# A change to a kernel

A Trainium2 kernel in raw Bass. Each change is traced through the code before it is run; then its result is given, and at the end why.

## The inputs

From the reference program:

~~~python
D_MODEL = 1024
BATCH = 1
SEQ = 512
DEPTH = 1
CHUNK = 64
Q_BLOCK = 128
N_MEM = 256
MIX_WIDTH = D_MODEL
FOX_WIDTH = MIX_WIDTH // 2
HGRN_WIDTH = MIX_WIDTH - FOX_WIDTH
FOX_HEAD_DIM = 64
FOX_HEADS = FOX_WIDTH // FOX_HEAD_DIM
HGRN_KEY_DIM = 128
HGRN_HEADS = HGRN_WIDTH // HGRN_KEY_DIM
HGRN_VAL_DIM = HGRN_WIDTH // HGRN_HEADS
X_HEADS = 4
X_HEAD_DIM = D_MODEL // X_HEADS
D_FF = 4 * D_MODEL
EPS = 1e-6
SPLITS = (FOX_WIDTH, FOX_WIDTH, FOX_WIDTH, FOX_HEADS, HGRN_WIDTH, HGRN_WIDTH, HGRN_WIDTH, HGRN_WIDTH)
IN_COLS = sum(SPLITS)
CONV_CH = D_MODEL
CONV_K = 31
D_INNER = 2 * D_MODEL
HEAD_DIM = 64
N_HEADS = D_INNER // HEAD_DIM
N_GROUPS = 8
HEADS_PER_GROUP = N_HEADS // N_GROUPS
D_STATE = 128
SSM_CONV_K = 4
XBC_CH = D_INNER + 2 * N_GROUPS * D_STATE
FFN_HIDDEN = ((8 * D_MODEL // 3 + 255) // 256) * 256
RMS_EPS = 1e-6
LN_EPS = 1e-5
OFF_Z = 2 * CONV_CH
OFF_XBC = OFF_Z + D_INNER
OFF_DT = OFF_XBC + XBC_CH
OFF_GATE = OFF_DT + N_HEADS
def setup_inputs(seed=0):
    out = dict(first_inputs(seed))
    for name, value in second_inputs(seed + 1).items():
        if name != "x":
            out[name + "_2"] = value
    return out
def setup_inputs(seed=0):
    import zlib
    import numpy as np
    out = dict(_drawn_inputs(seed))
    spreads = {}
    factors = {'hgrn_lb_logits': 7.492,
     'hgrn_norm_g': 4.696,
     'norm_x_g': 8.0,
     'norm_mem_g': 8.0,
     'gate_b_2': 8.0,
     'glu_b_2': 5.726,
     'conv_dw_b_2': 3.191,
     'conv_ln_b_2': 6.3,
     'conv_pw_b_2': 3.911,
     'ssm_conv_b_2': 2.914,
     'norm_ff_g': 8.0}
    for name, (base, spread) in spreads.items():
        noise = np.random.default_rng([zlib.crc32(name.encode()), seed]).standard_normal(out[name].shape)
        drawn = base * np.exp(spread * noise) if base else spread * noise
        out[name] = jnp.asarray(drawn.astype(out[name].dtype))
    for name, factor in factors.items():
        out[name] = (out[name] * factor).astype(out[name].dtype)
    return out
~~~

## The kernel

This version passes the check below. Parts that the changes do not touch are left out, as marked.

~~~python
from contextlib import ExitStack
import concourse.bass as bass
from concourse import mybir
import numpy as np
P = 128
S = 512
D = 1024
KT = D // P
TT = S // P
NMEM = 256
MT = NMEM // P
EPS = 1e-6
# ... lines 13 to 17 left out
FD = 64
# ... lines 19 to 21 left out
CONV_K = 31
SK = 4
GROUPS = 8
HPG = 4
NSH = GROUPS * HPG
FF2 = 2816
# ... lines 28 to 34 stand in the diff
I32 = mybir.dt.int32
ALU = mybir.AluOpType
ACT = mybir.ActivationFunctionType
AX_X = mybir.AxisListType.X
def stream():
    at, out = {}, []
    def add(name, items):
        at[name] = len(out)
# ... lines 43 to 55 left out
                 [("w1", KT * c + t) for t in range(KT)] + [("w2", t, c) for t in range(KT)]])
    add("dt", [("dt", 0)])
    add("glu", [x for t in range(KT) for x in (("val", t), ("glu", t))])
# ... lines 59 to 65 stand in the diff
    add("gconv", [("gconv", t) for t in range(KT)])
    add("pw", [("pw", t) for t in range(KT)])
    add("w_out2", [("w_out2", t) for t in range(KT)])
    f = 0
    for c, n in enumerate(CHUNK2):
        add(f"gu{c}", [x for t in range(n) for x in (("gate", f + t), ("up", f + t))])
# ... lines 72 to 76 left out
AT, STREAM = stream()
# ... lines 78 to 111 left out
ARENA = 15366
# ... lines 113 to 116 left out
def block_kernel(nc, xT, memT, weights, weights6, vectors, consts, scratch, spill, outT):
    with ExitStack() as ctx:
# ... lines 119 to 121 left out
        def sem(name):
            if name not in sems:
                sems[name] = ctx.enter_context(nc.semaphore(name))
            return sems[name]
# ... lines 126 to 137 left out
        std = sb("std", [P, S])
        sq = sb("sq", [P, 2, S])
        xt = sb("xt", [P, 2, S])
        small = sb("small", [P, 256])
        arena = sb("arena", [P, ARENA])
# ... lines 143 to 145 left out
        def carve(base, at, *shape):
            n = int(np.prod(shape))
            a = base[:, at[0]:at[0] + n]
            at[0] += n
            assert at[0] <= (ARENA if base is arena else 2 * KT * S), at[0]
            if len(shape) == 2:
                return a.rearrange("p (a b) -> p a b", a=shape[0])
            if len(shape) == 3:
                return a.rearrange("p (a b c) -> p a b c", a=shape[0], b=shape[1])
            return a
        bank = [ctx.enter_context(nc.psum_tensor(f"bank{s}", [P, S], F32)) for s in range(4)]
        work = [ctx.enter_context(nc.psum_tensor(f"work{s}", [P, S], F32)) for s in range(4)]
        def V(name, t=0, n=1):
            return vec[:, VOFF[name] + t:VOFF[name] + t + n]
        def C(name, t=0):
            return cst[:, COFF[name] + t * P:COFF[name] + (t + 1) * P]
        ones, ident, tri = C("ones"), C("ident"), C("tri")
# ... lines 163 to 169 left out
        at = [0]
# ... lines 171 to 176 left out
        at = [0]
# ... lines 178 to 180 left out
        at = [r1]
        fPT = carve(arena, at, 2, S)
        at = [r1 + HG * S]
        memk, memv = carve(arena, at, KT * NMEM), carve(arena, at, MT, D)
        at = [r4]
        fS = carve(arena, at, 4, S)
        at = [r1 + 2 * S]
        nfb = carve(arena, at, 2, S)
        at = [0]
        xqf, xP = carve(arena, at, KT * S), carve(arena, at, 4, NMEM)
        at = [r1]
        xPT = carve(arena, at, 2, MT, S)
        at = [0]
        VW = S + CONV_K - 1
        vpad = carve(arena, at, KT, VW)
        r5 = at[0]
        rawp = carve(arena, at, 2, S + SK - 1)
        xf = carve(arena, at, 4, S)
        xdt, xde, btok = carve(arena, at, TT, 2 * P), carve(arena, at, 3, 2 * P), carve(arena, at, 3, P)
        zs2 = carve(arena, at, 2, 2, S)
        cbm, Ab, Mm = carve(arena, at, S), carve(arena, at, 2, S), carve(arena, at, 2, S)
        Ss, acs = carve(arena, at, 3, P), carve(arena, at, S)
        staged = reset
        lev = cst[:, COFF["lev"]:COFF["lev"] + 2 * S]
# ... lines 205 to 211 stand in the diff
        def cv(t):
            return vpad[:, t, 0:S]
# ... lines 214 to 220 stand in the diff
        bank_free = [sem(f"bank_free{s}") for s in range(4)]
        wk_done = [sem(f"wk_done{s}") for s in range(4)]
        wk_free = [sem(f"wk_free{s}") for s in range(4)]
        x_ready, h_upd, sq_done, ssum_rdy = sem("x_ready"), sem("h_upd"), sem("sq_done"), sem("ssum_rdy")
# ... lines 225 to 237 left out
        uses, used = {}, [0] * 4
        def wait_full(eng, key):
            b, n = uses[key]
            eng.wait_ge(wk_done[b], n + 1)
            return work[b]
        def free(ins, key):
            ins.then_inc(wk_free[uses[key][0]], 1)
        def wait_read(eng, key):
            b, n = uses[key]
            eng.wait_ge(wk_free[b], n + 1)
        block = ctx.enter_context(nc.Block())
        @block.tensor
        def _(pe):
            mm, turn = nc.tensor.matmul, nc.tensor.transpose
            def strip(j, X, kts=range(KT), xn=None, i=None, per=4, w=S):
# ... lines 253 to 256 left out
                for n, k in enumerate(kts):
                    if xn is not None:
                        pe.wait_ge(x_ready, val(xn[n] + 1, i, KT))
# ... lines 260 to 262 left out
                    last = mm(bank[s][:, 0:w], lo, tile(X[0], k, w), start=False, stop=(n == len(kts) - 1))
                last.then_inc(strip_done, 1)
            def tiles_from(name, n=KT):
                return [XN[name] + k for k in range(n)]
            def work_bank(key, b):
                uses[key] = (b, used[b])
                if used[b]:
                    pe.wait_ge(wk_free[b], used[b])
                used[b] += 1
                return work[b]
            def norm(k, b=3):
                w = work_bank(("norm", k), b)
                pe.wait_ge(ssum_rdy, k + 1)
                mm(w[:, :], ones, ssum[:, :], start=True, stop=True).then_inc(wk_done[b], 1)
            def turn_tile(key, b, src, n=TT):
                w = work_bank(key, b)
                for c in range(n):
                    last = turn(w[:, c * P:(c + 1) * P], src[:, c * P:(c + 1) * P], ident)
                last.then_inc(wk_done[b], 1)
# ... lines 282 to 298 left out
            for t in range(HG):
                for l in range(LEVELS):
# ... lines 301 to 312 left out
                    for c in range(TT):
                        last = mm(w[:, c * P:(c + 1) * P], a[:, c * P:(c + 1) * P], b[:, c * P:(c + 1) * P],
                                  start=True, stop=True)
                    last.then_inc(wk_done[l % 2], 1)
# ... lines 317 to 321 left out
                for c in range(3):
                    last = mm(w[:, c * P:(c + 1) * P], hkt[:, c, :], hgi[:, c, t * P:(t + 1) * P],
                              start=True, stop=True)
                last.then_inc(wk_done[3], 1)
# ... lines 326 to 328 left out
                for c in range(TT):
                    last = mm(w[:, c * P:(c + 1) * P], hgi[:, c, t * P:(t + 1) * P], hattn[:, c * P:(c + 1) * P],
                              start=True, stop=(c == 0))
                    if c:
                        last = mm(w[:, c * P:(c + 1) * P], hS[:, c - 1, :], hZ[:, 2, c * P:(c + 1) * P],
                                  start=False, stop=True)
                last.then_inc(wk_done[2], 1)
                w = work_bank(("hn", t), 3)
                wait_read(pe, ("ho", t))
                mm(w[:, :], ones, sq[:, t % 2, :], start=True, stop=True).then_inc(wk_done[3], 1)
            def nf(hd):
# ... lines 340 to 342 left out
                mm(w[:, :], ident[0:FH, hd:hd + 1].broadcast_to([FH, P]), fneg[0:FH, :], start=True,
                   stop=True).then_inc(wk_done[2], 1)
            def fox_scores(u):
                hd, i = u // TT, u % TT
# ... lines 347 to 350 left out
                mm(w[:, i * P:(i + 1) * P], ident_bf[:, :], neg_bf[:, :], start=False, stop=True)\
                    .then_inc(wk_done[u % 2], 1)
            def fox_out(u):
                hd, i = u // TT, u % TT
# ... lines 355 to 358 left out
                for c in range(i + 1):
                    last = mm(work[3][po:po + FD, i * P:(i + 1) * P], fv[:, c, hd * FD:(hd + 1) * FD],
                              fPT[:, u % 2, c * P:(c + 1) * P], start=(c == 0), stop=(c == i))
                if u % 8 == 7:
                    last.then_inc(wk_done[3], 1)
# ... lines 364 to 395 left out
            def x_scores(u):
# ... lines 397 to 400 left out
                for c in range(2):
                    k = 2 * a + c
                    last = mm(w[:, 0:NMEM], xqf[:, k * S + i * P:k * S + (i + 1) * P],
                              memk[:, k * NMEM:(k + 1) * NMEM], start=(c == 0), stop=(c == 1))
                last.then_inc(wk_done[u % 2], 1)
            def x_out(k):
# ... lines 407 to 409 left out
                for c in range(MT):
                    last = mm(w[:, :], memv[:, c, k * P:(k + 1) * P], xPT[:, a % 2, c, :],
                              start=(c == 0), stop=(c == MT - 1))
                last.then_inc(wk_done[3], 1)
# ... lines 414 to 445 left out
            w = work_bank("dacs", 2)
            pe.wait_ge(sem("s_acs"), 1)
            for c in range(TT):
                turn(w[:, c * NSH:(c + 1) * NSH], xt[0:NSH, 1, c * P:(c + 1) * P], ident[0:NSH, 0:NSH])
# ... lines 450 to 455 stand in the diff
                    pe.wait_ge(sem("g_xf"), 4 * g + q + 1)
                    turn_tile(("x", g, q), q, x[q])
                pe.wait_ge(sem("g_xf"), 4 * g + 4)
                turn_tile(("b", g), 2, x[2], 3)
                w = work_bank(("cb", g), 3)
                for c in range(TT):
# ... lines 462 to 518 stand in the diff
                    norm(NORM["conv"])
                if n == 5:
# ... lines 521 to 528 left out
            for c, nt in enumerate(CHUNK2):
                if c == 0:
                    for n in range(2 * nt):
                        strip(AT["gu0"] + n, XA, xn=tiles_from("ffn") if n == 0 else None)
# ... lines 533 to 542 left out
        def _(sp):
# ... lines 544 to 565 left out
        def _(pool):
            def low(j):
# ... lines 568 to 616 stand in the diff
                pool.drain().then_inc(h_upd, 1)
            lows(AT["gu0"] + 4, NS)
        @block.scalar
        def _(act):
            act_ = nc.scalar.activation
            def high(j, i=None, per=4):
                act.wait_ge(raw_ready[j % 2], val(16 * (j // 2 + 1), i, 8 * per))
                act_(wh[j % 4][:, :], raw[j % 2][:, :], ACT.Copy)
                act_(wl[j % 4][:, :], raw[j % 2][:, :], ACT.Copy, scale=-1.0).then_inc(w_neg, 1)
            def step(j, i=None, per=4, last=False):
                if j + 4 < NS and not last:
                    act.wait_ge(strip_done, val(j + 1, i, per))
                    high(j + 4, i, per)
            def square(src, t, k, w=S):
                act.wait_ge(h_upd, k + 1)
                act_(sq[:, t % 2, 0:w], src, ACT.Square).then_inc(sq_done, 1)
            def high_tile(src, g, t, k, w=S):
                act.wait_ge(h_upd, k + 1)
                act_(tile(XA[0], t, w), src, ACT.Identity, scale=g).then_inc(hi_done, 1)
                act_(sq[:, t % 2, 0:w], src, ACT.Square).then_inc(sq_done, 1)
# ... lines 637 to 639 left out
            def eps_ap(e):
                return cst[:, COFF["eps"] + (0 if e == EPS else 1):COFF["eps"] + (0 if e == EPS else 1) + 1]
# ... lines 642 to 650 left out
            act_(neg_bf[:, :], C("neg"), ACT.Copy).then_inc(const_rdy, 1)
            root(NORM["in"])
            act.wait_ge(sem("lb_sub"), 1)
            act_(s_tmp[:, 4:12], s_tmp[:, 4:12], ACT.Exp).then_inc(sem("lb_exp"), 1)
# ... lines 655 to 657 left out
            for n in range(3 * HG):
                step(AT["hgrn"] + n)
                t = n % 4
                if n < 4:
                    act.wait_ge(sem("hg_raw"), n + 1)
                    act_(tile(hb, t), tile(hkk, t), ACT.Sigmoid)
                    act_(tile(hkk, t), tile(hkk, t), ACT.Sigmoid, scale=-1.0).then_inc(sem("hg_sig"), 1)
# ... lines 665 to 682 left out
            def level_exps(t, l):
# ... lines 684 to 687 left out
                act_(e[:, :, half:], e[:, :, half:], ACT.Exp).then_inc(sem("h_e"), 1)
            for t in range(HG):
                if t == 0:
                    level_exps(t, 1)
                for l in range(1, LEVELS):
# ... lines 693 to 702 left out
                    if t == 2 and l == 5:
                        act.wait_ge(sem("f_abs"), 1)
                        act_(xt[0:FH, 0, :], xt[0:FH, 0, :], ACT.Exp, scale=-1.0).then_inc(sem("f_exp"), 1)
# ... lines 706 to 709 left out
                act_(hE[:, 0, :], hE[:, 0, :], ACT.Exp).then_inc(sem("h_eb"), 1)
                act.wait_ge(sem("h_z"), 7 * t + LEVELS - 1)
                act_(hE[:, 1, :], tile(hb, t), ACT.Exp).then_inc(sem("h_eb"), 1)
# ... lines 713 to 725 left out
            def nf(hd):
                ps = wait_full(act, ("nf", hd))
# ... lines 728 to 789 left out
            for t in range(KT):
                act.wait_ge(sem("pre_x"), t + 1)
                act_(tile(XA[0], t), xt[:, t % 2, :], ACT.Copy).then_inc(hi_done, 1)
            step(AT["dt"])
            act.wait_ge(sem("s_abs"), 1)
            act_(xt[0:NSH, 0, :], xt[0:NSH, 0, :], ACT.Exp, scale=-1.0)
            act_(s_nea[0:NSH, :], V("a_log")[0:NSH, :], ACT.Exp).then_inc(sem("s_exp"), 1)
            act.wait_ge(sem("s_one"), 1)
            act_(xt[0:NSH, 1, :], xt[0:NSH, 1, :], ACT.Ln).then_inc(sem("s_exp"), 1)
            act.wait_ge(sem("s_acs"), 1)
            act.dma_start(scratch, acs[0:NSH, :]).then_inc(sem("acs_out"), 16)
            for n in range(2 * KT):
                j, t = AT["glu"] + n, n // 2
                step(j)
                if n % 2:
                    if t > 1:
                        act.wait_ge(sem("glu_v"), t - 1)
                    act.wait_ge(strip_done, j + 1)
# ... lines 808 to 817 stand in the diff
                ins.then_inc(bank_free[j % 4], 1)
            def group_in(g, k):
                j = AT["ssd", g, k]
# ... lines 821 to 823 left out
                if k < 4:
# ... lines 825 to 828 left out
                    leave(act_(r[:, SK - 1:], ps[:, :], ACT.Copy), j)
                    act.drain()
                    ct = [2 * g, 2 * g + 1, 16 + g, 24 + g][k]
                    act_(x, r[:, 0:S], ACT.Identity, bias=V("sc_b", ct), scale=V("sc_w", ct * SK))
                    act.drain().then_inc(sem("g_tap"), 1)
                else:
                    if g >= 2:
                        act.wait_ge(x_ready, x_of_group(g - 2) + 2)
                    leave(act_(zs2[:, g % 2, k - 4, :], ps[:, :], ACT.Silu), j)
                    act.drain().then_inc(sem("g_z"), 1)
                if 1 <= k <= 4:
                    act.wait_ge(sem("g_raw"), 4 * g + k)
                    if g >= 2:
                        act.wait_ge(sem("g_y"), 2 * g - 2)
                    act_(xfs[g % 2][k - 1], xt[:, (k - 1) % 2, :], ACT.Silu).then_inc(sem("g_xf"), 1)
# ... lines 844 to 859 stand in the diff
                if q:
# ... lines 861 to 867 stand in the diff
                act.wait_ge(strip_done, j + 1)
                if after:
                    act.wait_ge(*after)
                leave(act_(gates[t], bank[j % 4][:, :], ACT.Sigmoid, bias=V("gate_b", col + t)), j)
            act.wait_ge(sem("acs_out"), 16)
# ... lines 873 to 883 stand in the diff
                            if t:
                                act.wait_ge(sem("out0"), 16 * t)
                            leave(act_(staged, bank[j % 4][:, :], ACT.Copy), j)
                            act.drain().then_inc(sem("staged"), 1)
# ... lines 888 to 904 stand in the diff
                        y_square(g, 0)
                    elif k == 5 and g + 1 < GROUPS:
                        spread(2 * g + 2)
            y_square(GROUPS - 1, 1)
            act.wait_ge(sem("out0"), 16 * KT)
            act.dma_start(acc.rearrange("p (a b) -> p a b", a=KT), spill).then_inc(sem("acc_in"), 16)
            gate("gssm", KT, 6)
            group_root(GROUPS - 1)
            gate("gssm", KT, 7)
# ... lines 914 to 931 left out
            for t in range(KT):
                gate("gconv", 0, t, (sem("acc_g"), KT))
            act.drain().then_inc(sem("gates_s"), 1)
            for t in range(KT):
                step(AT["pw"] + t)
                act.wait_ge(sem("mixed"), t + 1)
                act_(tile(XA[0], t), tile(acc, t), ACT.Copy).then_inc(hi_done, 1)
            for n in range(KT):
# ... lines 940 to 942 left out
                if n == 0:
                    act.wait_ge(x_ready, XN["mix"] + KT)
# ... lines 945 to 953 left out
            for c, nt in enumerate(CHUNK2):
                turns = nt // 2
                with act.Fori(0, turns) as i:
                    for u in range(4):
                        step(AT[f"gu{c}"] + u, i)
                        if u % 2 == 0:
                            act.wait_ge(sem("ff_g"), i * 2 + (k + u // 2 + 1))
                            act_(sq[:, u // 2, :], xt[:, u // 2, :], ACT.Sigmoid).then_inc(sem("ff_s"), 1)
# ... lines 962 to 968 left out
        def _(dve):
            TTop, STT, TS = nc.vector.tensor_tensor, nc.vector.scalar_tensor_tensor, nc.vector.tensor_scalar
# ... lines 971 to 974 left out
            def leave(ins, j):
                ins.then_inc(bank_free[j % 4], 1)
            def split(src, X, k, w=S):
                copy(tile(X[0], k, w), src)
                dve.drain()
                TTop(tile(X[1], k, w), src, tile(X[0], k, w).bitcast(F32), ALU.subtract).then_inc(x_ready, 1)
# ... lines 981 to 987 left out
            def low_tile(src, g, t, name, w=S):
                dve.wait_ge(hi_done, HI[name] + t + 1)
                STT(tile(XA[1], t, w), src, g, tile(XA[0], t, w).bitcast(F32), ALU.mult, ALU.subtract)\
                    .then_inc(x_ready, 1)
# ... lines 992 to 1021 left out
            for n in range(3 * HG):
# ... lines 1023 to 1025 left out
                if 10 <= n <= 11:
                    dve.wait_ge(wk_done[t % 2], uses[("gi", t - 2)][1] + 1)
# ... lines 1028 to 1176 left out
            def fox_logits(u):
                hd, n = u // TT, (u % TT + 1) * P
                if u % TT == 0:
                    wait_read(dve, ("nf", hd))
                ps = wait_full(dve, ("fs", u))
                if u >= 4:
                    dve.wait_ge(wk_done[2], uses[("ft", u - 4)][1] + 1)
# ... lines 1184 to 1187 left out
            def mem_in_strip(n):
# ... lines 1189 to 1192 left out
                else:
                    t = n - KT
                    if t >= 2:
                        dve.wait_ge(wk_done[2], uses[("mv", t - 2)][1] + 1)
# ... lines 1197 to 1204 left out
            def split_work(key, k):
# ... lines 1206 to 1209 left out
                dve.drain().then_inc(x_ready, 1)
# ... lines 1211 to 1244 left out
            for u in range(XH * TT):
# ... lines 1246 to 1249 left out
                if u + 2 < XH * TT:
                    if u > 1:
                        dve.wait_ge(wk_done[2], uses[("xt", u - 2)][1] + 1)
# ... lines 1253 to 1294 left out
            def pre_low(t):
                dve.wait_ge(hi_done, HI["pre"] + t + 1)
                TTop(tile(XA[1], t), xt[:, t % 2, :], tile(XA[0], t).bitcast(F32), ALU.subtract).then_inc(x_ready, 1)
# ... lines 1298 to 1306 left out
            leave(TS(acs[0:NSH, :], ps[0:NSH, :], V("dt_b")[0:NSH, :], None, ALU.add), AT["dt"])
            dve.drain()
            STT(xt[0:NSH, 0, :], acs[0:NSH, :], -1.0, acs[0:NSH, :], ALU.mult, ALU.max)
            dve.drain().then_inc(sem("s_abs"), 1)
            one_plus(NSH, sem("s_exp"), sem("s_one"))
            log_one_plus(NSH, sem("s_exp"))
            STT(xt[0:NSH, 1, :], acs[0:NSH, :], 0.0, xt[0:NSH, 1, :], ALU.max, ALU.add)
            dve.drain()
            TS(acs[0:NSH, :], xt[0:NSH, 1, :], s_nea[0:NSH, :], -1.0, ALU.mult, ALU.mult)
            dve.drain()
# ... lines 1317 to 1335 stand in the diff
                ps = taken(j)
                v = vpad[:, t, CONV_K - 1:]
                leave(STT(v, ps[:, :], V("glu_b", t), sq[:, t % 2, :], ALU.add, ALU.mult), j)
# ... lines 1339 to 1344 stand in the diff
                dve.wait_ge(sem("g_tap"), 4 * g + k + 1)
                for tap in range(1, SK):
                    STT(x, rawp[:, k % 2, tap:tap + S], V("sc_w", ct * SK + tap), x, ALU.mult, ALU.add)
# ... lines 1348 to 1350 left out
            def heads(a):
                return a.rearrange("p c (h v) -> p c h v", h=2)
# ... lines 1353 to 1359 stand in the diff
                              dt.broadcast_to([P, TT, 2, 64]), ALU.mult), ("x", g, q))
                ps = wait_full(dve, ("cb", g))
# ... lines 1362 to 1388 stand in the diff
                free(STT(y, xfs[g % 2][q], V("dskip", 2 * g + q), ps[:, :], ALU.mult, ALU.add), ("y", g, q))
                dve.wait_ge(sem("g_z"), 2 * g + q + 1)
                dve.drain()
# ... lines 1392 to 1404 stand in the diff
                for q in range(2):
                    copy(tile(XB[0], 2 * (g % 4) + q), zs2[:, g % 2, q, :])
                dve.drain()
                for q in range(2):
                    k = 2 * (g % 4) + q
                    TTop(tile(XB[1], k), zs2[:, g % 2, q, :], tile(XB[0], k).bitcast(F32), ALU.subtract)\
                        .then_inc(x_ready, 1)
            ssm_y = std
            for g in range(-1, GROUPS):
                for k in range(6):
                    if g >= 0:
                        if k == 0:
# ... lines 1417 to 1438 stand in the diff
                dve.drain()
                TTop(ssum[:, :], ssum[:, :], cv(n), ALU.add)
# ... lines 1441 to 1471 left out
            for n in range(KT):
                dve.wait_ge(hi_done, HI["conv"] + n + 1)
                TTop(tile(XB[1], n), cv(n), tile(XB[0], n).bitcast(F32), ALU.subtract).then_inc(x_ready, 1)
            dve.wait_ge(sem("gates_s"), 2)
            def mix_low(n):
                dve.wait_ge(hi_done, HI["mix"] + n + 1)
                TTop(tile(XA[1], n), tile(acc, n), tile(XA[0], n).bitcast(F32), ALU.subtract).then_inc(x_ready, 1)
# ... lines 1479 to 1542 left out
def strip_of(w, n, k0=0, kn=KT):
    part = w[k0 * P:(k0 + kn) * P, n * P:(n + 1) * P]
    if part.shape[1] < P:
        part = np.pad(part, ((0, 0), (0, P - part.shape[1])))
# ... lines 1547 to 1551 left out
def lay_out(x):
# ... lines 1553 to 1556 left out
    part = {n: w_in[:, o[i]:o[i + 1]] for i, n in enumerate(["fq", "fk", "fv", "ff", "gq", "gf", "gi", "gg"])}
# ... lines 1558 to 1567 left out
    cols = {"mix_g": g["norm_mix_g"], "mem_g": g["norm_mem_g"], "x_g": g["norm_x_g"], "ff_g": g["norm_ff_g"],
# ... lines 1569 to 1574 left out
    cols = {k: columns(v) for k, v in cols.items()}
# ... lines 1576 to 1593 left out
~~~

## The check

Each version is built for the chip and then run in the instruction-level simulator with its race detector on. The run must end, and the outputs must be finite and agree with the reference within bounds. A version can fail by a data race, a semaphore race, a deadlock, NaN or inf, wrong values, a read of memory that it has not written, or a refusal by the build. The simulator fills memory that was never written with NaN and refuses most reads of bytes that still belong to an earlier tile.

## Change 1, to the kernel above

~~~diff
--- before.py
+++ after.py
@@ -28,7 +28,7 @@
 F2T = FF2 // P
 CHUNK2 = [8, 8, 6]
 STRIP = KT * P
-OUT0_AT = {2: [0], 3: [1, 2], 4: [3, 4], 5: [5, 6, 7]}
+OUT0_AT = {(5, 4): [0], (5, 5): [1, 2], (6, 0): [3, 4], (6, 1): [5], (6, 2): [6, 7]}
 F32 = mybir.dt.float32
 F32R = mybir.dt.float32r
 BF16 = mybir.dt.bfloat16
@@ -59,7 +59,7 @@
     for g in range(GROUPS):
         for k, item in enumerate(group_strips(g)):
             add(("ssd", g, k), [item])
-            for t in OUT0_AT.get(k, []) if g == 5 else []:
+            for t in OUT0_AT.get((g, k), []):
                 add(("out0", t), [("ssmout", t, 0)])
     add("gssm", [("gssm", t) for t in range(KT)])
     add("ssmout1", [("ssmout", t, 1) for t in range(KT)])
@@ -205,7 +205,7 @@
         xfs = [[lev[:, 0:S], lev[:, S:2 * S], acs, rstd[:, :]], [xf[:, n, :] for n in range(4)]]
         gates = [lev[:, 0:S], lev[:, S:2 * S], acs, rstd[:, :], zs2[:, 0, 0, :], zs2[:, 0, 1, :],
                  xt[:, 0, :], xt[:, 1, :]]
-        dacs = carve(arena, at, 2, TT, NSH)
+        dts, cols = carve(arena, at, TT, NSH), carve(arena, at, TT, NSH)
         at = [r5]
         acc = carve(arena, at, KT * S)
         mu, rs2 = carve(arena, at, S), carve(arena, at, S)
@@ -214,7 +214,9 @@
         s_lb, s_oml, s_nea = small[:, 0:4], small[:, 4:8], small[:, 8:9]
         s_nm, s_rs, s_ri, s_eb = small[:, 16:20], small[:, 20:24], small[:, 28:32], small[:, 24:28]
         s_tmp = small[:, 32:64]
-        s_dte, s_dl = small[:, 64:72], small[:, 72:80]
+        s_gr = small[:, 64:68]
+        dte = small[:, 68:68 + 3 * NSH].rearrange("p (c h) -> p c h", c=3)
+        dl = small[:, 68 + 3 * NSH:68 + 5 * NSH].rearrange("p (c h) -> p c h", c=2)
         raw_ready = [sem(f"raw_ready{s}") for s in range(NRAW)]
         w_neg, strip_done = sem("w_neg"), sem("strip_done")
         w_lo = [sem(f"w_lo{s}") for s in range(4)]
@@ -450,6 +452,11 @@
                 last = turn(w[:, (TT + c) * NSH:(TT + c + 1) * NSH], acs[0:NSH, c * P:(c + 1) * P],
                             ident[0:NSH, 0:NSH])
             last.then_inc(wk_done[2], 1)
+            def last_rows():
+                w = work_bank("aend", 3)
+                wait_read(pe, "dacs")
+                mm(w[:, 0:3 * NSH], ident[:, P - 1:P].broadcast_to([P, P]), cols[:, 0:3, :].rearrange("p c h -> p (c h)"),
+                   start=True, stop=True).then_inc(wk_done[3], 1)
             def group_turns(g):
                 x = xfs[g % 2]
                 for q in range(2):
@@ -462,57 +469,72 @@
                     last = mm(w[:, c * P:(c + 1) * P], x[2][:, c * P:(c + 1) * P], x[3][:, c * P:(c + 1) * P],
                               start=True, stop=True)
                 last.then_inc(wk_done[3], 1)
-            def pair_states(g, q):
-                w = work_bank(("st", g, q), 0)
+            def group_states(g):
                 wait_read(pe, ("b", g))
-                pe.wait_ge(sem("g_xde"), 2 * g + q + 1)
-                for c in range(3):
-                    last = mm(w[:, c * P:(c + 1) * P], btok[:, c, :], xde[:, c, q * P:(q + 1) * P],
-                              start=True, stop=True)
-                last.then_inc(wk_done[0], 1)
+                pe.wait_ge(sem("g_xde"), g + 1)
+                for q in range(2):
+                    w = work_bank(("st", g, q), q)
+                    for c in range(3):
+                        last = mm(w[:, c * P:(c + 1) * P], btok[:, c, :], xde[:, c, q * P:(q + 1) * P],
+                                  start=True, stop=True)
+                    last.then_inc(wk_done[q], 1)
             def pair_out(g, q):
-                w = work_bank(("y", g, q), 1)
+                w = work_bank(("y", g, q), q)
+                pe.wait_ge(sem("g_st"), 2 * g + q + 1)
                 pe.wait_ge(sem("g_cp"), 2 * g + q + 1)
-                pe.wait_ge(sem("g_ab"), 2 * g + q + 1)
-                for hh in range(2):
-                    o = w[hh * 64:(hh + 1) * 64, :]
-                    for c in range(TT):
-                        last = mm(o[:, c * P:(c + 1) * P], xdt[:, c, q * P + hh * 64:q * P + (hh + 1) * 64],
+                for c in range(TT):
+                    for hh in range(2):
+                        last = mm(w[hh * 64:(hh + 1) * 64, c * P:(c + 1) * P],
+                                  xdt[:, c, q * P + hh * 64:q * P + (hh + 1) * 64],
                                   Mm[:, hh, c * P:(c + 1) * P], start=True, stop=(c == 0))
-                        if c:
-                            last = mm(o[:, c * P:(c + 1) * P], Ss[:, c - 1, hh * 64:(hh + 1) * 64],
-                                      Ab[:, hh, c * P:(c + 1) * P], start=False, stop=True)
-                last.then_inc(wk_done[1], 1)
-            def group_norm(g):
+                    for hh in range(2 if c else 0):
+                        last = mm(w[hh * 64:(hh + 1) * 64, c * P:(c + 1) * P],
+                                  Ss[:, c - 1, hh * 64:(hh + 1) * 64],
+                                  Ab[:, hh, c * P:(c + 1) * P], start=False, stop=True)
+                last.then_inc(wk_done[q], 1)
+            def group_sums(g):
                 w = work_bank(("gn", g), 3)
                 pe.wait_ge(sem("g_sq"), g + 1)
-                mm(w[:, :], ones, sq[:, 0, :], start=True, stop=False)
-                mm(w[:, :], ones, sq[:, 1, :], start=False, stop=True).then_inc(wk_done[3], 1)
+                for c in range(TT):
+                    for q in range(2):
+                        last = mm(w[:, c:c + 1], sq[:, q, c * P:(c + 1) * P], ones[:, 0:1],
+                                  start=(q == 0), stop=(q == 1))
+                last.then_inc(wk_done[3], 1)
+            def group_spread(g):
+                w = work_bank(("gr", g), 3)
+                pe.wait_ge(sem("g_rr"), g + 1)
+                for c in range(TT):
+                    last = mm(w[:, c * P:(c + 1) * P], s_gr[:, c:c + 1].broadcast_to([P, P]), ident,
+                              start=True, stop=True)
+                last.then_inc(wk_done[3], 1)
             for g in range(-1, GROUPS):
                 for k in range(6):
                     if g + 1 < GROUPS:
                         strip(AT["ssd", g + 1, k], XA)
-                        for t in OUT0_AT.get(k, []) if g == 4 else []:
+                        for t in OUT0_AT.get((g + 1, k), []):
                             strip(AT["out0", t], XB, xn=tiles_from("y0") if t == 0 else None)
                     else:
                         strip(AT["gssm"] + k, XA)
                     if g < 0:
+                        if k == 0:
+                            last_rows()
                         continue
                     if k == 0:
                         group_turns(g)
                     elif k == 1:
-                        pair_states(g, 0)
+                        group_states(g)
                         if g:
-                            group_norm(g - 1)
+                            group_sums(g - 1)
                     elif k == 2:
                         pair_out(g, 0)
-                    elif k == 3:
-                        pair_states(g, 1)
+                    elif k == 3 and g:
+                        group_spread(g - 1)
                     elif k == 5:
                         pair_out(g, 1)
             strip(AT["gssm"] + 6, XA)
-            group_norm(GROUPS - 1)
+            group_sums(GROUPS - 1)
             strip(AT["gssm"] + 7, XA)
+            group_spread(GROUPS - 1)
             for n in range(KT):
                 strip(AT["ssmout1"] + n, XB, xn=tiles_from("y1") if n == 0 else None)
                 if n == 2:
@@ -568,49 +590,14 @@
                 w = weights[j] if j < NS_FULL else weights6[j - NS_FULL]
                 pool.wait_ge(w_neg, j + 1)
                 pool.dma_start(wl[j % 4][:, 0:w.shape[1]], w, accum_op=ALU.add).then_inc(w_lo[j % 4], 16)
-            first = (AT["ssd", 0, 0] + 4) // 4 * 4
-            for j in range(first):
-                low(j)
             if LAST_BLOCK == 1:
+                for j in range(AT["dt"]):
+                    low(j)
                 return
-            def decays(g, q):
-                n, hd = 2 * g + q, 4 * g + 2 * q
-                a4 = Ab.rearrange("p h (c l) -> p h c l", c=TT)
-                acol = dacs[:, 1, :, hd:hd + 2].rearrange("p c (h o) -> p h c o", o=1)
-                pool.wait_ge(sem("spread"), 16 * (n + 1))
-                if n == 0:
-                    wait_read(pool, "dacs")
-                sub = nc.gpsimd.tensor_tensor
-                sub(s_dte.rearrange("p (h c o) -> p h c o", h=2, o=1), a4[:, :, :, P - 1:P], acol, ALU.subtract)
-                pool.drain().then_inc(sem("g_dte"), 1)
-                sub(Mm.rearrange("p h (c l) -> p h c l", c=TT), a4, acol.broadcast_to([P, 2, TT, P]), ALU.subtract)
-                pool.drain()
-                nc.gpsimd.tensor_scalar(Mm[:, :, :], Mm[:, :, :], 0.0, None, ALU.min)
-                pool.drain().then_inc(sem("g_seg"), 1)
-            def decayed_c(g, q):
-                pool.wait_ge(sem("g_exp"), 3 * (2 * g + q) + 3)
-                pool.wait_ge(sem("g_xf"), 4 * g + 4)
-                c = xfs[g % 2][3].rearrange("p (a b) -> p a b", a=1)
-                nc.gpsimd.tensor_tensor(Ab[:, :, :], Ab[:, :, :], c.broadcast_to([P, 2, S]), ALU.mult)
-                pool.drain().then_inc(sem("g_ab"), 1)
-            j = first
-            for g in range(-1, GROUPS):
-                for k in range(6):
-                    at_slot = AT["ssd", g + 1, k] if g + 1 < GROUPS else AT["gssm"] + k
-                    at_slot += len(OUT0_AT.get(k, [])) if g == 4 else 0
-                    if k in (1, 4) and g >= 0:
-                        decayed_c(g, k // 3)
-                    while j <= at_slot + 4:
-                        low(j)
-                        j += 1
-                    if k == 5 and g + 1 < GROUPS:
-                        decays(g + 1, 0)
-                    if k == 2 and g >= 0:
-                        decays(g, 1)
             def lows(j, end):
                 for n in range(j, end):
                     low(n)
-            lows(j, AT["gu0"] + 4)
+            lows(0, AT["gu0"] + 4)
             for n in range(KT):
                 pool.wait_ge(sem("post_x"), n + 1)
                 nc.gpsimd.tensor_tensor(tile(h, n), tile(h, n), xt[:, n % 2, :], ALU.add)
@@ -808,10 +795,11 @@
                     act_(sq[:, t % 2, :], bank[j % 4][:, :], ACT.Sigmoid, bias=V("glu_b", KT + t))
                     act.drain().then_inc(bank_free[j % 4], 1)
             ps = wait_full(act, "dacs")
-            free(act_(dacs.rearrange("p a b c -> p (a b c)"), ps[:, 0:2 * TT * NSH], ACT.Copy), "dacs")
+            act_(dts.rearrange("p b c -> p (b c)"), ps[:, 0:TT * NSH], ACT.Copy)
+            free(act_(cols.rearrange("p b c -> p (b c)"), ps[:, TT * NSH:2 * TT * NSH], ACT.Copy), "dacs")
             def spread(n):
                 if n:
-                    act.wait_ge(wk_done[1], uses[("y", (n - 1) // 2, (n - 1) % 2)][1] + 1)
+                    act.wait_ge(wk_done[(n - 1) % 2], uses[("y", (n - 1) // 2, (n - 1) % 2)][1] + 1)
                 act.dma_start(Ab[:, :, :], scratch[2 * n:2 * n + 2, :].partition_broadcast(P))\
                     .then_inc(sem("spread"), 16)
             def leave(ins, j):
@@ -844,16 +832,20 @@
             def x_of_group(g):
                 return XN["y0" if g < 4 else "y1"] + 2 * (g % 4)
             def exps(g, q):
-                n = 2 * g + q
-                act.wait_ge(sem("g_dte"), n + 1)
-                act_(s_dte, s_dte, ACT.Exp).then_inc(sem("g_exp"), 1)
-                act.wait_ge(sem("g_seg"), n + 1)
-                act_(Mm[:, :, :], Mm[:, :, :], ACT.Exp).then_inc(sem("g_exp"), 1)
-                a4 = Ab.rearrange("p h (c l) -> p h c l", c=TT)
-                act_(s_dl.rearrange("p (h c o) -> p h c o", h=2, o=1), a4[:, :, :, P - 1:P], ACT.Exp)
+                n, hd = 2 * g + q, 4 * g + 2 * q
+                act.wait_ge(sem("spread"), 16 * (n + 1))
+                for hh in range(2):
+                    for c in range(TT):
+                        act_(Mm[:, hh, c * P:(c + 1) * P], Ab[:, hh, c * P:(c + 1) * P], ACT.Relu, scale=-1.0,
+                             bias=cols[:, c, hd + hh:hd + hh + 1])
                 act.drain()
-                act_(Ab[:, :, :], Ab[:, :, :], ACT.Exp)
-                act.drain().then_inc(sem("g_exp"), 1)
+                act_(Mm[:, :, :], Mm[:, :, :], ACT.Exp, scale=-1.0).then_inc(sem("g_exp"), 1)
+                act_(Ab[:, :, :], Ab[:, :, :], ACT.Exp).then_inc(sem("g_exp"), 1)
+            def chunk_ends():
+                ps = wait_full(act, "aend")
+                act.wait_ge(sem("s_dte"), 1)
+                act_(dl.rearrange("p c h -> p (c h)"), ps[:, NSH:3 * NSH], ACT.Exp)
+                free(act_(dte.rearrange("p c h -> p (c h)"), dte.rearrange("p c h -> p (c h)"), ACT.Exp), "aend")
             def y_square(g, q):
                 act.wait_ge(sem("g_y"), 2 * g + q + 1)
                 ins = act_(sq[:, q, :], zs2[:, g % 2, q, :], ACT.Square)
@@ -861,7 +853,7 @@
                     ins.then_inc(sem("g_sq"), 1)
             def group_root(g):
                 ps = wait_full(act, ("gn", g))
-                free(act_(std[:, :], ps[:, :], ACT.Sqrt, bias=eps_ap(EPS), scale=1.0 / (2 * P)), ("gn", g))
+                free(act_(s_gr, ps[:, 0:TT], ACT.Sqrt, bias=eps_ap(EPS), scale=1.0 / (2 * P)), ("gn", g))
             def gate(name, col, t, after=None):
                 j = AT[name] + t
                 step(j)
@@ -873,11 +865,16 @@
             spread(0)
             for g in range(-1, GROUPS):
                 for k in range(6):
-                    if k == 3 and g >= 0:
-                        exps(g, 1)
+                    if g >= 0:
+                        if k == 1:
+                            exps(g, 0)
+                        elif k == 2 and g:
+                            group_root(g - 1)
+                        elif k == 4:
+                            exps(g, 1)
                     if g + 1 < GROUPS:
                         group_in(g + 1, k)
-                        for t in OUT0_AT.get(k, []) if g == 4 else []:
+                        for t in OUT0_AT.get((g + 1, k), []):
                             j = AT["out0", t]
                             step(j)
                             act.wait_ge(strip_done, j + 1)
@@ -888,17 +885,16 @@
                             act.wait_ge(sem("staged"), t + 1)
                             act.dma_start(spill[:, t, :], staged).then_inc(sem("out0"), 16)
                     else:
-                        gate("gssm", KT, k, (sem("g_y"), 13 + k) if k < 2 else (x_ready, x_of_group(6) + 2))
+                        gate("gssm", KT, k, (sem("g_y"), 13 + min(k, 1)) if k < 4 else (x_ready, x_of_group(6) + 2))
                     if g < 0:
+                        if k == 1:
+                            chunk_ends()
                         continue
                     if k == 0:
                         if g:
                             y_square(g - 1, 1)
-                        exps(g, 0)
                         ps = wait_full(act, ("b", g))
                         free(act_(btok[:, :, :], blocks(ps[:, 0:3 * P]), ACT.Copy), ("b", g))
-                    elif k == 1 and g:
-                        group_root(g - 1)
                     elif k == 2:
                         spread(2 * g + 1)
                     elif k == 4:
@@ -1317,19 +1313,21 @@
             nc.vector.tensor_tensor_scan(acs[0:NSH, :], reset[0:NSH, :], acs[0:NSH, :], 0.0, ALU.mult, ALU.add)
             dve.drain().then_inc(sem("s_acs"), 1)
             def depthwise(part):
-                t, first = part // 4, CONV_K - 1 - part % 4 * 8
+                t, first = part // 8, CONV_K - 1 - part % 8 * 4
                 v, c = vpad[:, t, :], ssum[:, :]
-                if part % 4 == 0:
+                if part % 8 == 0:
                     TS(c, v[:, CONV_K - 1:], V("dw_w", t * CONV_K + CONV_K - 1), V("dw_b", t), ALU.mult, ALU.add)
-                for k in range(min(first, CONV_K - 2), max(first - 8, -1), -1):
+                for k in range(min(first, CONV_K - 2), max(first - 4, -1), -1):
                     dve.drain()
                     STT(v[:, 0:S] if k == 0 else c, v[:, k:k + S], V("dw_w", t * CONV_K + k), c, ALU.mult, ALU.add)
                 dve.drain()
-            parts = iter(range(4 * KT))
-            glu_parts = [0, 2, 1, 2, 1, 2, 1, 1]
-            dw_slots = {(g, k): 1 for g in range(GROUPS) for k in (3, 5)}
-            dw_slots |= {(4, 2): 1, (4, 3): 2, (4, 4): 1, (4, 5): 4}
-            assert sum(glu_parts) + sum(dw_slots.values()) == 4 * KT
+            parts = iter(range(8 * KT))
+            glu_parts = [2, 3, 3, 3, 4, 3, 3, 3]
+            dw_slots = {(-1, k): 1 for k in range(6)}
+            dw_slots |= {(g, k): n for g in range(GROUPS) for k, n in ((3, 1), (5, 2))}
+            for at_slot, n in (((4, 4), 1), ((4, 5), 2), ((5, 0), 2), ((5, 1), 1), ((5, 2), 2), ((7, 0), 1), ((7, 1), 1)):
+                dw_slots[at_slot] = dw_slots.get(at_slot, 0) + n
+            assert sum(glu_parts) + sum(dw_slots.values()) == 8 * KT
             for t in range(KT):
                 j = AT["glu"] + 2 * t
                 dve.wait_ge(bank_free[(j + 1) % 4], (j + 1) // 4 + 1)
@@ -1339,6 +1337,11 @@
                 dve.drain().then_inc(sem("glu_v"), 1)
                 for _ in range(glu_parts[t]):
                     depthwise(next(parts))
+            def chunk_ends():
+                ps = wait_full(dve, "aend")
+                TTop(dte.rearrange("p c h -> p (c h)"), ps[:, 0:3 * NSH],
+                     cols[:, 0:3, :].rearrange("p c h -> p (c h)"), ALU.subtract)
+                dve.drain().then_inc(sem("s_dte"), 1)
             def convolve(g, k):
                 ct = [2 * g, 2 * g + 1, 16 + g, 24 + g][k]
                 x = xt[:, k % 2, :]
@@ -1353,7 +1356,7 @@
             def group_tokens(g):
                 for q in range(2):
                     ps = wait_full(dve, ("x", g, q))
-                    dt = dacs[:, 0, :, 4 * g + 2 * q:4 * g + 2 * q + 2].rearrange("p c (h o) -> p c h o", o=1)
+                    dt = dts[:, :, 4 * g + 2 * q:4 * g + 2 * q + 2].rearrange("p c (h o) -> p c h o", o=1)
                     if g == 0:
                         wait_read(dve, "dacs")
                     free(TTop(heads(xdt[:, :, q * P:(q + 1) * P]), ps[:, :].rearrange("p (c h v) -> p c h v", c=TT, h=2),
@@ -1362,27 +1365,32 @@
                 free(TTop(blocks(cbm), blocks(ps[:, :]),
                           tri.rearrange("p (a b) -> p a b", a=1).broadcast_to([P, TT, P]), ALU.mult), ("cb", g))
                 dve.drain()
-            def to_end(g, q):
-                dve.wait_ge(sem("g_exp"), 3 * (2 * g + q) + 1)
-                TTop(heads(xde[:, :, q * P:(q + 1) * P]), heads(xdt[:, 0:3, q * P:(q + 1) * P]),
-                     s_dte.rearrange("p (h c o) -> p c h o", h=2, o=1)[:, 0:3].broadcast_to([P, 3, 2, 64]), ALU.mult)
+            def to_end(g):
+                if g == 0:
+                    wait_read(dve, "aend")
+                TTop(xde.rearrange("p c (h v) -> p c h v", h=HPG), xdt[:, 0:3, :].rearrange("p c (h v) -> p c h v", h=HPG),
+                     dte[:, :, HPG * g:HPG * (g + 1)].rearrange("p c (h o) -> p c h o", o=1).broadcast_to([P, 3, HPG, 64]),
+                     ALU.mult)
                 dve.drain().then_inc(sem("g_xde"), 1)
             def products(g, q):
                 n = 2 * g + q
-                dve.wait_ge(sem("g_exp"), 3 * n + 2)
+                dve.wait_ge(sem("g_exp"), 2 * n + 1)
                 TTop(Mm[:, :, :], Mm[:, :, :], cbm.rearrange("p (a b) -> p a b", a=1).broadcast_to([P, 2, S]), ALU.mult)
+                dve.wait_ge(sem("g_exp"), 2 * n + 2)
+                c = xfs[g % 2][3].rearrange("p (a b) -> p a b", a=1)
+                TTop(Ab[:, :, :], Ab[:, :, :], c.broadcast_to([P, 2, S]), ALU.mult)
+                dve.drain().then_inc(sem("g_cp"), 1)
+            def states(g, q):
                 ps = wait_full(dve, ("st", g, q))
-                dve.wait_ge(sem("g_exp"), 3 * n + 3)
                 copy(Ss[:, 0, :], ps[:, 0:P])
                 for c in (1, 2):
                     dve.drain()
-                    dl = s_dl.rearrange("p (h c) -> p h c", h=2)[:, :, c:c + 1].broadcast_to([P, 2, 64])
-                    TTop(Ss[:, c, :].rearrange("p (h v) -> p h v", h=2),
-                         Ss[:, c - 1, :].rearrange("p (h v) -> p h v", h=2), dl, ALU.mult)
-                    dve.drain()
-                    ins = TTop(Ss[:, c, :], Ss[:, c, :], ps[:, c * P:(c + 1) * P], ALU.add)
+                    for hh in range(2):
+                        hd = 4 * g + 2 * q + hh
+                        ins = STT(Ss[:, c, hh * 64:(hh + 1) * 64], Ss[:, c - 1, hh * 64:(hh + 1) * 64],
+                                  dl[:, c - 1, hd:hd + 1], ps[:, c * P + hh * 64:c * P + (hh + 1) * 64], ALU.mult, ALU.add)
                 free(ins, ("st", g, q))
-                dve.drain().then_inc(sem("g_cp"), 1)
+                dve.drain().then_inc(sem("g_st"), 1)
             def pair_out(g, q):
                 ps = wait_full(dve, ("y", g, q))
                 y = ssm_y[:, :]
@@ -1392,13 +1400,16 @@
                 z = zs2[:, g % 2, q, :]
                 TTop(z, y, z, ALU.mult)
                 dve.drain().then_inc(sem("g_y"), 1)
+            def group_recip(g):
+                wait_read(dve, ("gn", g))
+                nc.vector.reciprocal(s_gr, s_gr)
+                dve.drain().then_inc(sem("g_rr"), 1)
             def group_out(g):
-                wait_read(dve, ("gn", g))
-                nc.vector.reciprocal(std[:, :], std[:, :])
-                dve.drain()
+                ps = wait_full(dve, ("gr", g))
                 for q in range(2):
                     z = zs2[:, g % 2, q, :]
-                    STT(z, z, V("ssm_g", 2 * g + q), std[:, :], ALU.mult, ALU.mult)
+                    ins = STT(z, z, V("ssm_g", 2 * g + q), ps[:, :], ALU.mult, ALU.mult)
+                free(ins, ("gr", g))
                 dve.drain()
                 if g == 4:
                     dve.wait_ge(strip_done, AT["out0", KT - 1] + 1)
@@ -1417,22 +1428,27 @@
                             if g:
                                 pair_out(g - 1, 1)
                             group_tokens(g)
-                            to_end(g, 0)
+                            to_end(g)
                         elif k == 1:
                             products(g, 0)
+                            states(g, 0)
                         elif k == 2:
                             if g:
-                                group_out(g - 1)
-                            to_end(g, 1)
-                        elif k == 3:
+                                group_recip(g - 1)
                             pair_out(g, 0)
-                        elif k == 4:
-                            products(g, 1)
-                        for _ in range(dw_slots.get((g, k), 0)):
-                            depthwise(next(parts))
+                            states(g, 1)
+                        elif k == 3 and g:
+                            group_out(g - 1)
                     if g + 1 < GROUPS and (k < 3 or k == 4):
                         convolve(g + 1, min(k, 3))
+                    if k == 4 and g >= 0:
+                        products(g, 1)
+                    if (g, k) == (-1, 0):
+                        chunk_ends()
+                    for _ in range(dw_slots.get((g, k), 0)):
+                        depthwise(next(parts))
             pair_out(GROUPS - 1, 1)
+            group_recip(GROUPS - 1)
             group_out(GROUPS - 1)
             copy(ssum[:, :], cv(0))
             for n in range(1, KT):
~~~

### Trace

**Step 1, the hunks.**
- `OUT0_AT` is keyed by (group, slot). The stream, PE and ACT follow it.
- `dacs` (256 words) becomes `dts` and `cols` (128 + 128).
- `small` gains `s_gr` 64:68, `dte` 68:164 and `dl` 164:228.
- PE adds `last_rows` (bank 3). `group_states` uses banks 0 and 1, `pair_out` uses bank q with a new c/hh order, and `group_sums` and `group_spread` use bank 3.
- Pool loses `decays` and `decayed_c`, keeping `lows`.
- ACT: `exps` uses Relu, and `chunk_ends`, a [P,4] `group_root` and new gate waits appear.
- DVE: 64 depthwise parts, plus `chunk_ends`, whole-group `to_end`, `products` with Ab, `states`, `group_recip` and a `group_out` that reads PSUM.

**Step 2, spill strips.** Out0 strips follow ssd (5,4), (5,5), (6,0), (6,1), (6,2), carrying 0 / 1,2 / 3,4 / 5 / 6,7. PE and ACT both index `(g + 1, k)`, as the stream does. The first runs at loop g=4, k=4. `group_out(3)` supplies the last y0 tiles on DVE at g=4, k=3. The last run at g=5, k=2, and `group_out(4)` at g=5, k=3 keeps its wait on `strip_done` for out0 7 before XB is rewritten. No cycle: those strips need XB, weights and ACT evacuation, none of which needs `group_out(4)`.

**Step 3, space and names.** The arena total is unchanged, since 256 = 128 + 128. In `small`, 68 + 96 + 64 = 228 ≤ 256. Printed slices below 64 do not overlap. Whether a left-out line uses columns above 80 cannot be read.

**Step 4, chunk ends.** `last_rows` waits for `dacs` to be read; that increment sits on the ACT copy of `cols`, after the copy of `dts`. The product selects row 127 of `cols`: 96 columns, chunks 0 to 2. DVE subtracts `cols` from PSUM (one PSUM input), drains and raises `s_dte`. ACT waits for it, so the two never read bank 3 together. ACT then takes columns 32:96, chunks 1 and 2, into `dl`, exponentiates `dte` and frees `aend`. `to_end(0)` has `wait_read(dve, "aend")`, which covers both. Order at g=-1: PE slot 0, DVE slot 0 after `convolve(0,0)`, ACT slot 1 after `group_in(0,1)`, which needs only g_raw 1. No cycle.

**Step 5, exps.** Relu(-a + acol) followed by Exp with scale -1 gives exp(min(a - acol, 0)), the former value. `cols` was written by ACT, with drains in `group_in` between. Mm is drained before its Exp, and Ab is read before being overwritten in place. Is Mm still read by PE? `spread(n)` waited for y of n-1, and `exps` waits 16(n+1), so n=1 starts after y(0,0), n=8 after y(3,1), n=15 after y(7,0). One spread is in flight at a time: exps(g,0) at k=1 precedes spread(2g+1) at k=2, and exps(g,1) at k=4 precedes spread(2g+2) at k=5.

**Step 6, the waits that left with Pool.** These are `spread`, `dacs`, `g_exp` 3n+3 and `g_xf` 4g+4. DVE now reads C, `xfs[g % 2][3]`, without waiting on g_xf. `products` waits g_exp 2n+1 and 2n+2, raised by ACT after it wrote C; `wait_full(dve, ("cb", g))` also implies g_xf 4g+4. ACT overwrites that slot for g+2 only after g_y 2g+2, beyond products(g,1). The remaining `lows` still wait `w_neg` j+1 for each accumulate, so `wl` keeps its order.

**Step 7, banks 0 and 1.** PE order is x(g,0), x(g,1), st(g,0), st(g,1), y(g,0), y(g,1). Frees come from `group_tokens` k=0, `states` k=1 and k=2, `pair_out(g,0)` k=2 and `pair_out(g,1)` at the next k=0, before `group_tokens`. Each precedes the next fill's need. Ss is shared by q=0 and q=1: DVE runs `pair_out(g,0)`, which waits for y(g,0), before `states(g,1)`. For g+1, `pair_out(g,1)` comes first. `xde` is rewritten after both st results were waited for, and `xdt` after y(g-1,1).

**Step 8, accumulation.** In `pair_out` hh=0 writes partitions 0–63 and hh=1 writes 64–127. Does the second start clear the first's bits? The Trainium skill's PSUM page confines the clear to the bank in the written 32-partition quadrants, so hh=1 leaves hh=0's bits, and the Ss terms add. In `group_sums` column c closes (q=0, q=1) before c+1 starts; later clears touch bits, not data.

**Step 9, norm path.** sums put token totals on partitions, [P,4]; `group_root` writes `s_gr`, `group_recip` inverts it, and `group_spread` yields s_gr[n,c] on every partition. For g=1: y_square(0,1) k=0, sums k=1, root and recip k=2, spread and `group_out` k=3, then `group_in(2,4)` needs no x_ready; for g=2, `group_in(3,4)` needs group 1's, just made at k=3. `s_gr` is rewritten after gn(g), which PE completes after gr(g-1). `sq[:,0]` is rewritten at k=4, after root at k=2. Tail: sums(7) follows gssm 6, ACT root(7) precedes gate 7, recip(7) then spread(7): no cycle. Bank 3 runs cb, gn, gr with one free each.

**Step 10, gates.** gates[2] and gates[3] are `acs` and `rstd`, group 6's B and C. g_y ≥ 14 follows products(6,1) and PE's cb(6). gates[4] and [5] are zs2 slot 0 and still wait for group 6's x_ready, made at g=7, k=3.

**Step 11, depthwise.** Part 0 does taps 30..27, part 1 does 26..23, part 7 does 2..0: 4 + 24 + 3 = 31. glu_parts sum to 24; slots give 6 + 24 + 10 = 40, total 64. Cumulative parts 2, 5, 8, 11, 15 never pass the tiles ready.

**Step 12, states arithmetic.** Ss_c = Ss_{c-1}·dl[c-1] + st_c, with a drain before each c; STT takes one PSUM input and a [P,1] scalar. The multiplier is chunk c's decay, as before. `to_end` covers four heads in `dte[:, :, 4g:4g+4]`, matching xde's columns.

**Step 13, weighing.** No fault follows from the printed lines. The riskiest new access is DVE's write of Ss for q=1 while PE might still read q=0, closed by `wait_full(dve, ("y", g, q))` in the `pair_out` before `states(g, 1)`. Residual doubt lies in the unseen uses of `small` and the builder's view of one-column matmuls. The forecast is a pass.

Verdict before the run: it passes the check (chance of passing: 87 in 100).

### Result

The version passed the check. It also gave the right result on a Trainium2 chip.

## Why change 1 passed

A near version failed with a data race:

~~~text
PsumBankConflict: PSUM bank conflict (core 0): DVE READ(work3) and the earlier Activation READ(work3) both use PSUM bank 7, partitions 0-31, and nothing orders them: the earlier instruction is Activation instruction #652 and engine DVE is only synchronized with Activation instructions through #646.
Prior Instruction I-10526 : ACT Activation wait:S[wk_done3]>=27 out=[dt.float32@small_set+164:[[256, 128], [1, 64]]] in=[dt.float32@work3_set+32:[[512, 128], [1, 64]], 0, -1, 0] func=ActivationFunctionType.Exp 
[cut]
~~~

From that version to this one (the hunks that bear on the fault; 4 others are left out):

~~~diff
--- before.py
+++ after.py
@@ -837,13 +837,13 @@
                 for hh in range(2):
                     for c in range(TT):
-                        ins = act_(Mm[:, hh, c * P:(c + 1) * P], Ab[:, hh, c * P:(c + 1) * P], ACT.Exp,
-                                   bias=nacs[:, c, hd + hh:hd + hh + 1])
-                ins.then_inc(sem("g_exp"), 1)
+                        act_(Mm[:, hh, c * P:(c + 1) * P], Ab[:, hh, c * P:(c + 1) * P], ACT.Relu, scale=-1.0,
+                             bias=cols[:, c, hd + hh:hd + hh + 1])
                 act.drain()
+                act_(Mm[:, :, :], Mm[:, :, :], ACT.Exp, scale=-1.0).then_inc(sem("g_exp"), 1)
                 act_(Ab[:, :, :], Ab[:, :, :], ACT.Exp).then_inc(sem("g_exp"), 1)
             def chunk_ends():
                 ps = wait_full(act, "aend")
-                act_(dl.rearrange("p c h -> p (c h)"), ps[:, NSH:3 * NSH], ACT.Exp, scale=-1.0)
                 act.wait_ge(sem("s_dte"), 1)
+                act_(dl.rearrange("p c h -> p (c h)"), ps[:, NSH:3 * NSH], ACT.Exp)
                 free(act_(dte.rearrange("p c h -> p (c h)"), dte.rearrange("p c h -> p (c h)"), ACT.Exp), "aend")
             def y_square(g, q):
@@ -1340,6 +1340,6 @@
             def chunk_ends():
                 ps = wait_full(dve, "aend")
-                TTop(dte.rearrange("p c h -> p (c h)"), nacs[:, 0:3, :].rearrange("p c h -> p (c h)"),
-                     ps[:, 0:3 * NSH], ALU.subtract)
+                TTop(dte.rearrange("p c h -> p (c h)"), ps[:, 0:3 * NSH],
+                     cols[:, 0:3, :].rearrange("p c h -> p (c h)"), ALU.subtract)
                 dve.drain().then_inc(sem("s_dte"), 1)
             def convolve(g, k):
~~~

The easiest place to break is bank 3 in the two `chunk_ends` functions. DVE reads `ps[:, 0:3 * NSH]` of "aend" and ACT reads `ps[:, NSH:3 * NSH]` of the same work bank, and both are released by the same `wk_done[3]` count. Here ACT runs `act.wait_ge(sem("s_dte"), 1)` before its read into `dl`. DVE raises `s_dte` on a drain after its own read, so DVE's read comes first and ACT's second.

The near version placed the `dl` read above that wait. Its message names that instruction: output `small_set+164` with 64 columns is `dl` (68 + 96 = 164), and input `work3_set+32` is column NSH. DVE's reader is cut from the message, but it can only be the `TTop` in DVE's `chunk_ends`: PE refills bank 3 only after ACT frees "aend", so any later DVE read of that bank is ordered behind ACT's `dl` read. ACT instruction #652 and DVE's read had nothing between them.

The rule stands in the message, and the Trainium skill's PSUM page agrees: two engines on one bank and quadrant collide, reads against reads included. After the pair, `free(..., "aend")` on ACT's following `dte` Exp hands the bank back. The clamp (the `Relu`) and the signs also differ between the two versions, but the message does not concern them. The stated pass on a chip agrees with this ordering.

The trace in hindsight. The forecast was right. Step 4 decided it: it followed DVE's read, the drain, `s_dte` and then ACT's read, and concluded that the two never read bank 3 together, which is exactly what the near version lacked. Step 9 is false where it says "group_in(2,4) needs no x_ready": the test is `if g >= 2`, so group 2 waits for `x_of_group(0) + 2`, which `group_out(0)` supplies at g=1, k=3, one slot earlier. Step 13 named the `Ss` write as riskiest; its order is sound. The pass settles the doubts over unseen uses of `small` and over one-column matmuls in the build. The space remark in step 3 rested partly on left-out lines.

To carry over. When a change lets two engines read one PSUM result, check that a semaphore orders the two reads themselves, since both waiting on the producer's count leaves them free to collide in the bank.
